# A change to a kernel

A Trainium2 kernel in Tile. Each change is traced through the code before it is run; then its result is given, and at the end why.

## The inputs

From the reference program:

~~~python
D_MODEL = 1024
BATCH = 1
SEQ = 512
DEPTH = 1
DEC_BATCH = 8
DEC_SEQ = 8
PAST_LEN = 2048
PAGE_SIZE = 128
N_HEADS = 8
N_KV_HEADS = 2
HEAD_DIM = 64
Q_GROUP = N_HEADS // N_KV_HEADS
WINDOW = 128
ATT_WIDTH = N_HEADS * HEAD_DIM
KV_WIDTH = N_KV_HEADS * HEAD_DIM
CHUNK = 128
SGU_WIDTH = D_MODEL // 2
SGU_GROUPS = 4
SGU_GROUP_DIM = SGU_WIDTH // SGU_GROUPS
N_BRANCH = 2
SPLITS = (ATT_WIDTH,
          ATT_WIDTH + KV_WIDTH,
          ATT_WIDTH + 2 * KV_WIDTH,
          ATT_WIDTH + 2 * KV_WIDTH + SGU_WIDTH,
          ATT_WIDTH + 2 * KV_WIDTH + 2 * SGU_WIDTH,
          ATT_WIDTH + 2 * KV_WIDTH + 2 * SGU_WIDTH + D_MODEL)
IN_WIDTH = ATT_WIDTH + 2 * KV_WIDTH + 2 * SGU_WIDTH + N_BRANCH * D_MODEL
PEER_HEADS = 8
PEER_N_KEYS = 128
PEER_N_EXPERTS = PEER_N_KEYS * PEER_N_KEYS
PEER_TOPK = 16
PEER_QDIM = 256
PEER_HALF = PEER_QDIM // 2
PEER_BLOCK = 256
PLE_DIM = 256
EPS = 1e-6
NEG_INF = -1e30
kernel_name = "hybrid_swa_sgu_peer_decoder_step"
~~~

The reference program's inputs, by name, type and shape:

~~~text
x_prompt: float32 [1, 512, 1024]
x_sample: float32 [8, 8, 1024]
cache_k: float32 [1, 8, 128, 2, 64]
cache_v: float32 [1, 8, 128, 2, 64]
p_prompt: float32 [1, 1, 512, 256]
p_sample: float32 [1, 8, 8, 256]
attn_norm_g: float32 [1, 1024]
w_in: float32 [1, 1024, 3840]
q_norm_g: float32 [1, 64]
k_norm_g: float32 [1, 64]
attn_sinks: float32 [1, 8]
sgu_norm_g: float32 [1, 512]
sgu_norm_b: float32 [1, 512]
sgu_w: float32 [1, 4, 128, 128]
sgu_b: float32 [1, 4, 128]
w_branch_a: float32 [1, 512, 1024]
w_branch_b: float32 [1, 512, 1024]
w_out: float32 [1, 1024, 1024]
ffn_norm_g: float32 [1, 1024]
peer_w_q: float32 [1, 1024, 2048]
peer_sub_keys: float32 [1, 8, 2, 128, 128]
peer_u: float32 [1, 16384, 1024]
peer_v: float32 [1, 16384, 1024]
ple_norm_g: float32 [1, 1024]
w_ple: float32 [1, 256, 1024]
w_ple_gate: float32 [1, 1024, 1024]
~~~

## The kernel

This version passes the check below. Parts that the changes do not touch are left out, as marked.

~~~python
from contextlib import ExitStack
import concourse.bass as bass
import concourse.tile as tile
from concourse import mybir
from concourse._compat import with_exitstack
F32 = mybir.dt.float32
F32R = mybir.dt.float32r
BF16 = mybir.dt.bfloat16
U32 = mybir.dt.uint32
AF = mybir.ActivationFunctionType
ALU = mybir.AluOpType
AX = mybir.AxisListType
PSUM = bass.MemoryType.PSUM
DRAM = bass.MemoryType.DRAM
P = 128
D = 1024
NT = 576
NB = 384
NA = 320
ND0 = NT - NB
KC = 8
NS = 64
NJ = 128
# ... lines 24 to 34 stand in the diff
@with_exitstack
def tile_decoder_step(ctx: ExitStack, tc: tile.TileContext, a, o):
    nc = tc.nc
    V, A, T, G, S = nc.vector, nc.scalar, nc.tensor, nc.gpsimd, nc.sync
    def pool(stack, name, bufs, side="left", **kw):
        return stack.enter_context(tc.tile_pool(name=name, bufs=bufs, side=side, reuse_waits="tile", **kw))
    const = pool(ctx, "const", 1)
    wp = pool(ctx, "wp", 2)
    dr = ctx.enter_context(tc.tile_pool(name="dr", bufs=1, space=DRAM))
    psM = ctx.enter_context(tc.tile_pool(name="psM", bufs=2, space=PSUM))
    def cload(name, shape):
        t = const.tile(shape, F32, name="c_" + name)
        S.dma_start(t, a[name])
        return t
# ... lines 49 to 51 left out
    def load_block(src, shape=(P, KC, P)):
        raw = wp.tile(list(shape), F32, name="w_raw", bufs=4)
        S.dma_start(raw, src)
        hi = wp.tile(list(shape), F32R, name="w_hi", bufs=3)
        lo = wp.tile(list(shape), F32R, name="w_lo", bufs=3)
        with tc.high_priority(offset=1000):
            split(raw, hi, lo)
        return hi, lo
    mark_pe = [None]
    def tform(ps, w, x, wk=0, nk=KC):
        n, i = 3 * nk, 0
        for k in range(nk):
            for wi, xi in ((0, 0), (0, 1), (1, 0)):
                mark_pe[0] = T.matmul(ps, lhsT=w[wi][:, wk + k, :], rhs=x[xi][k], start=i == 0,
                                      stop=i == n - 1)
                i += 1
    def after(ins, earlier):
        tc.add_manual_dep(ins.ins, earlier.ins.name, mybir.DependencyInfo(
            mybir.DependencyClass.NoSync, mybir.DependencyReason.DATA), reason="pace")
    def mm():
        return psM.tile([P, 512], F32, name="mm")
    eps = const.tile([P, 3], F32, name="eps")
    V.memset(eps[:, 0:1], EPS)
    V.memset(eps[:, 1:2], 64.0 * EPS)
    ones = const.tile([P, P], F32, name="ones")
# ... lines 77 to 94 stand in the diff
        def __init__(g, c0, tiles, blocks, slots, name):
            g.c0, g.tiles, g.blocks = c0, tiles, blocks
            g.n = sum(r for _, r in tiles)
            g.cols = slice(c0, c0 + g.n)
            g.samp = tiles[0][1] == NS
            g.slots, g.nm = slots, name
        def f4(g, dt=F32):
            return g.slots.tile([P, 4, g.n], dt, name=g.nm)
        def f8(g, dt=F32):
# ... lines 104 to 113 stand in the diff
        out(ps)
    def sumsq(g):
        tot = e1.tile([P, NA], F32, name="rstd", bufs=1)[:, :g.n]
        def add(k, x):
            sq = g.tt() if k else tot
            A.activation(sq, x, AF.Square)
            if k:
                V.tensor_tensor(tot, tot, sq, op=ALU.add)
            if k == KC - 1:
                A.activation(eps[:, 2:3], sq[:, 0:1], AF.Sqrt)
        return tot, add
    def normed(g, x, tot, gcol, hi, lo, keep=None):
        ps = bank("sc")
        nt = len(g.tiles)
        for i, (c, r) in enumerate(g.tiles):
            T.matmul(ps[:r, i:i + 1], lhsT=tot[:, c:c + r], rhs=ones[:, 0:1], start=True, stop=True)
        rs = e1.tile([P, 3], F32, name="rs", bufs=1)
        for r, c in ((NS, slice(0, 1)), (P, slice(1, nt))) if g.samp else ((P, slice(0, nt)),):
            A.activation(rs[:r, c], ps[:r, c], AF.Sqrt, scale=1.0 / D, bias=eps[:r, 0:1])
            V.reciprocal(rs[:r, c], rs[:r, c])
        rstd = bank("sc")[:, :g.n]
        for i, (c, r) in enumerate(g.tiles):
            dg = e1.tile([P, P], F32, name="pw", bufs=3)
            A.activation(dg[:r, :r], ident[:r, :r], AF.Copy, scale=rs[:r, i:i + 1])
            T.matmul(rstd[:, c:c + r], lhsT=ones[:r, :], rhs=dg[:r, :r], start=True, stop=True)
        for k in range(KC):
            xn_ = g.tt()
            V.scalar_tensor_tensor(xn_, x[k], vecs[:, gcol + k:gcol + k + 1], rstd, op0=ALU.mult, op1=ALU.mult)
# ... lines 142 to 169 stand in the diff
        V.tensor_tensor(mx, mx, sink, op=ALU.max)
        es = e2.tile([P, 4], F32, name="es")
        V.tensor_sub(es, sink, mx)
        nm = e2.tile([P, 4], F32, name="nm")
        V.tensor_scalar(nm, mx, -1.0, None, op0=ALU.mult)
        A.activation(es, es, AF.Exp)
        sm = e2.tile([P, 4], F32, name="sm")
        for i in range(4):
            A.activation(s[:, i, :nk], s[:, i, :nk], AF.Exp, bias=nm[:, i:i + 1],
                         accum_out=sm[:, i:i + 1])
        V.tensor_tensor(sm, sm, es, op=ALU.add)
        V.reciprocal(sm, sm)
        for i in range(4):
            V.tensor_scalar(s[:, i, :nk], s[:, i, :nk], sm[:, i:i + 1], None, op0=ALU.mult)
    def q_sums(g, h, sq):
        for i, b in enumerate(g.blocks):
            c0 = (i * 4 + h) * 2
            T.matmul(g.pq[:, c0:c0 + 2], lhsT=sq[:, g.lc(b):g.lc(b) + P], rhs=cs["bo2"], start=True, stop=True)
        if g.samp:
# ... lines 189 to 208 stand in the diff
        A.activation(rk, pk, AF.Sqrt, scale=1.0 / 64, bias=eps[:, 0:1])
        V.reciprocal(rk, rk)
        V.scalar_tensor_tensor(kT[:, g.cols], kraw, vecs[:, 17:18], rk, op0=ALU.mult, op1=ALU.mult)
        if g.samp:
# ... lines 213 to 246 stand in the diff
        pr = slice(kv * 64, kv * 64 + 64)
        qc = slice(g.lc(b), g.lc(b) + P)
        s = e2.tile([P, 4, 256], F32, name="s", bufs=3)
        for gg in range(2):
            sps = bank("sc").rearrange("p (b c) -> p b c", b=2)
            for h in (2 * gg, 2 * gg + 1):
                T.matmul(sps[:, h % 2, :nk], lhsT=g.qT[pr, h, qc], rhs=kT[pr, kc0:kc0 + nk],
                         start=True, stop=True)
            for h in (2 * gg, 2 * gg + 1):
                V.scalar_tensor_tensor(s[:, h, :nk], sps[:, h % 2, :nk], g.rq[:, b - g.blocks[0], h, kv:kv + 1],
                                       biasp[:, kv * 4 + h, 256 - nk:], op0=ALU.mult, op1=ALU.add)
        softmax(s, nk, cs["sink_p"][:, kv * 4:kv * 4 + 4])
        return s
    def values_p(g, b, kv, s, pvs):
# ... lines 261 to 263 left out
        for j in range(nk // P):
            pt = bank("pt")
# ... lines 266 to 289 left out
    def values_s(g, s):
        pT = e2.tile([P, 512], F32, name="pT")
        pt = bank("pt")
# ... lines 293 to 296 left out
        pt = bank("pt")
# ... lines 298 to 310 left out
        for u in range(2):
            pview = pvs[:, u * P:(u + 1) * P].rearrange("p (b g t) -> p g b t", b=4, g=4)
            cols = slice(u * 32, (u + 1) * 32)
            A.activation(g.qT[:, :, cols].rearrange("p g (b t) -> p g b t", b=4), pview, AF.Copy)
    def attention(g):
        nb = len(g.blocks)
        q_sums(g, *g.prev)
        g.rq = e2.tile([P, nb, 4, 2], F32, name="rq", bufs=1)
        A.activation(g.rq.rearrange("p n g k -> p (n g k)"), g.pq[:, :nb * 8], AF.Sqrt, bias=eps[:, 1:2])
        V.reciprocal(g.rq, g.rq)
        items = [(b, kv) for b in g.blocks for kv in range(2)]
        if g.samp:
            for u in range(2):
                T.matmul(g.pq[:, 32 + 2 * u:34 + 2 * u], lhsT=g.qsq[:, u].rearrange("p b g t -> p (b g t)"),
                         rhs=cs["bo2"], start=True, stop=True)
            g.rqs = e2.tile([P, 2, 2], F32, name="rqs", bufs=1)
            A.activation(g.rqs.rearrange("p u k -> p (u k)"), g.pq[:, 32:36], AF.Sqrt, bias=eps[:, 1:2])
            V.reciprocal(g.rqs, g.rqs)
            yield
            s = scores_s(g)
        yield
        nxt = scores_p(g, *items[0])
        if g.samp:
            values_s(g, s)
        for i, (b, kv) in enumerate(items):
            yield
            s = nxt
            if i + 1 < len(items):
                nxt = scores_p(g, *items[i + 1])
# ... lines 340 to 359 stand in the diff
            cols = slice(c, c + r)
            pt = bank("pt")
            for h in range(4):
                T.transpose(out=pt[:r, h * P:(h + 1) * P], in_=g.svT[:, h, cols], identity=ident)
            st = e2.tile([P, 6], F32, name="bst")
            V.bn_stats(st[:r], pt[:r])
            mv = e2.tile([P, 2], F32, name="bmv")
            V.bn_aggr(mv[:r], st[:r])
            rs = e2.tile([P, 1], F32, name="brs")
            A.activation(rs[:r], mv[:r, 1:2], AF.Sqrt, bias=eps[:r, 0:1])
            V.reciprocal(rs[:r], rs[:r])
            vn = e2.tile([P, 512], F32, name="vn", bufs=1)
            V.tensor_scalar(vn[:r], pt[:r], mv[:r, 0:1], rs[:r], op0=ALU.subtract, op1=ALU.mult)
            V.tensor_tensor(vn[:r], vn[:r], lng[:r, 0:512], op=ALU.mult)
            V.tensor_tensor(vn[:r], vn[:r], lng[:r, 512:], op=ALU.add)
            if samp:
                S.dma_start(o["vn"][P:], vn[:NS])
            elif g.c0 + c == NT - P:
                S.dma_start(o["vn"][0:P], vn)
            yield
            pm = bank("sc")
            pmv = pm[:, :4 * r].rearrange("p (g t) -> p g t", g=4)
            for h in range(4):
                T.matmul(pmv[:, h, :], lhsT=vn[:r, h * P:(h + 1) * P],
                         rhs=wmS[:, h, :] if samp else wmT[:, h, :], start=True, stop=True)
# ... lines 385 to 393 stand in the diff
            pt = e1.tile([P, 2, P], F32, name="pw", bufs=3)
            S.dma_start(pt[:, :, :r], a["pT"][:, :, c0:c0 + r])
            ph, pl = (e1.tile([P, 2, P], F32R, name="pw", bufs=3) for _ in range(2))
            split(pt[:, :, :r], ph[:, :, :r], pl[:, :, :r])
            for hh in range(2):
                ps = bank("pv")
                i = 0
                for k in range(2):
                    for xi, wi in ((ph, 0), (ph, 1), (pl, 0)):
                        T.matmul(ps[:r], lhsT=xi[:, k, :r], rhs=wl_[k][wi][:, hh * 512:(hh + 1) * 512],
                                 start=i == 0, stop=i == 5)
                        i += 1
# ... lines 406 to 440 stand in the diff
        for c in range(KC):
            w = load_block(a["w_br"][c])
            for i, (x, k0_) in enumerate(((ahl, 0), (mhl, 4))):
                sg = g.sgs[2 * c + i]
                joint(g, w, x, lambda ps: V.tensor_tensor(sg, sg, ps, op=ALU.mult), k0_, 4)
            gsum = g.tt()
            V.tensor_tensor(gsum, g.sgs[2 * c], g.sgs[2 * c + 1], op=ALU.add)
            if c % 4 == 0:
                h4 = [g.f4(F32R), g.f4(F32R)]
            for h, t in zip(g.hs, h4):
                h.append(t[:, c % 4, :])
            split(gsum, g.hs[0][c], g.hs[1][c])
            each(c)
    def out_proj(g, dcols, each=lambda c: None):
        x1 = g.f8()
        tot, add = sumsq(g)
        for c in range(KC):
            w = load_block(a["w_out"][c])
            xc = g.tt()
            S.dma_start(xc, a["xT"][c][:, g.cols])
            joint(g, w, g.hs, lambda ps: V.tensor_tensor(x1[c], ps, xc, op=ALU.add))
            src = slice(ND0 - g.c0, g.n) if g.samp else slice(0, g.n)
            S.dma_start(x1d[c][:, dcols], x1[c][:, src])
            if c:
                add(c - 1, x1[c - 1])
# ... lines 466 to 488 stand in the diff
    for c0, r in tilesA:
        acc_t = gp.tile([P, D], F32, name="acc")
        if r == NS:
            V.memset(acc_t[NS:], 0.0)
        for hh in range(2):
            pt = bank("pt")
            for k in range(4):
# ... lines 496 to 533 stand in the diff
        for i, b in enumerate(g.blocks):
            T.matmul(ps[:, i * P:(i + 1) * P], lhsT=qp[:, g.lc(b):g.lc(b) + P], rhs=sk, start=True, stop=True)
        if g.samp:
            if h < 4:
                scs[0] = bank("pv")[:, 0:P]
            T.matmul(scs[0][h // 4 * NS:(h // 4 + 1) * NS], lhsT=qp[:, 0:NS], rhs=sk, start=True, stop=True)
        A.activation(sc, ps[:, :2 * P].rearrange("p (t n) -> p t n", t=2), AF.Copy)
        todo = [(b + 1, h, sc[:, i, :]) for i, b in enumerate(g.blocks)]
        if g.samp and h >= 4:
            ss_ = tq.tile([P, P], F32, name="scs")
            A.activation(ss_, scs[0], AF.Copy)
            todo.insert(0, (0, h - 4, ss_))
        for ti, h_, src in todo:
# ... lines 547 to 553 left out
    def keys(g, x, each=lambda i: None):
        prev = None
        for i in range(16):
            h, c = i // 4 + i % 2 * 4, i // 2 % 2
            w = load_block(a["peer_wq"][2 * h + c])
            sk = tq.tile([P, P], F32, name="sk")
            S.dma_start(sk, a["sub_kT"][2 * h + c])
            qp = tq.tile([P, NA], F32, name="qp")[:, :g.n]
            joint(g, w, x, lambda ps: A.activation(qp, ps, AF.Copy))
            each(i)
            if prev:
                key_scores(g, *prev)
            prev = (h, c, qp, sk)
        key_scores(g, *prev)
# ... lines 568 to 572 left out
        def new(name, shape, dt=BF16, pl=None, **kw):
# ... lines 574 to 631 left out
        V.tensor_tensor(flat(ge), flat(posp), tab(0), op=ALU.is_ge)
# ... lines 633 to 642 left out
        V.tensor_reduce(den, gt, axis=AX.X, op=ALU.add)
# ... lines 644 to 647 left out
        V.tensor_tensor(flat(eq), flat(bbp), tab(2), op=ALU.is_equal)
# ... lines 649 to 659 left out
    steps, mark, done = [], [None], [0]
    def gather(n, after_):
        mark[0] = after_
        for _ in range(n if steps else 0):
            if done[0] >= 2 * NS and len(ixs) < 2:
                return
            next(steps[0], None)
            done[0] += 1
# ... lines 668 to 674 left out
    def gather_steps():
        for ti, ns in ((0, NS), (1, P)):
# ... lines 677 to 685 left out
            for s in range(ns):
                row_ = gather_row(a["peer_v"], ixs[ti][:, s:s + 1])
                V.scalar_tensor_tensor(accs[ti], row_, wts[:, s:s + 1], accs[ti], op0=ALU.mult, op1=ALU.add)
                yield
    credit = [0.0]
    def pay(x):
        credit[0] += x
        n = int(credit[0])
        credit[0] -= n
        gather(n, mark_pe[0])
    ewT = []
    def make_ew(e0, e1_, gtf):
# ... lines 698 to 730 stand in the diff
        iota = cs["iota"]
        gs = gsp.tile([P, NJ, TB], F32, name="gs")
        for t4 in range(0, TB, 4):
            pt = psB.tile([P, 512], F32, name=("sc", "pt", "pv")[t4 // 4 % 3])
            oa = gsp.tile([P, 4, P], F32, name="oa", bufs=2)
            ob = gsp.tile([P, 4, P], F32, name="ob", bufs=2)
            c = t0 + t4
            if t4 % 8 == 0:
                for t in range(4):
                    A.activation(oa[:, t, :], iota, AF.Abs, bias=ew[:, 0, c + t:c + t + 1])
                    A.activation(oa[:, t, :], oa[:, t, :], AF.Relu, scale=ew[:, 4, c + t:c + t + 1],
                                 bias=ew[:, 2, c + t:c + t + 1])
                V.tensor_tensor(ob, iota[:, None, :].to_broadcast([P, 4, P]),
                                ew[:, 1, c:c + 4][:, :, None].to_broadcast([P, 4, P]), op=ALU.is_equal)
            else:
                V.tensor_tensor(oa, iota[:, None, :].to_broadcast([P, 4, P]),
                                ew[:, 3, c:c + 4][:, :, None].to_broadcast([P, 4, P]), op=ALU.is_equal)
                for t in range(4):
                    V.tensor_scalar(ob[:, t, :], iota, ew[:, 1, c + t:c + t + 1], ew[:, 2, c + t:c + t + 1],
                                    op0=ALU.is_equal, op1=ALU.mult)
            for t in range(4):
                T.matmul(pt[:, t * P:(t + 1) * P], lhsT=oa[:, t, :], rhs=ob[:, t, :], start=True, stop=True)
# ... lines 753 to 818 stand in the diff
    pv_view = a["peer_v"].rearrange("(j i) d -> j i d", j=NJ)
    def add_x1(c):
        x1c = d2.tile([P, NB], F32, name="x1c")
        S.dma_start(x1c, x1d[c])
        for t in range(3):
            T.matmul(oacc[t][c // 4][:, (c % 4) * P:(c % 4 + 1) * P], lhsT=x1c[:, t * P:(t + 1) * P], rhs=ident,
                     start=False, stop=False)
    def tail_norm(x2, ss, r, xn3, xh, xl, bank):
        A.activation(ss[:r], ss[:r], AF.Sqrt, scale=1.0 / D, bias=eps[:r, 0:1])
        V.reciprocal(ss[:r], ss[:r])
        V.scalar_tensor_tensor(xn3[:r], x2[:r], ss[:r], pg[:r], op0=ALU.mult, op1=ALU.mult)
        for hh in range(2):
            ps = bank()[:, :4 * r].rearrange("p (k t) -> p k t", k=4)
            for k in range(4):
                T.transpose(out=ps[:, k, :], in_=xn3[:r, (hh * 4 + k) * P:(hh * 4 + k + 1) * P],
                            identity=ident[:r, :r])
# ... lines 835 to 844 left out
        for hh in range(2):
# ... lines 846 to 850 left out
    def tail_A(ti, w_pg):
        r = tilesA[ti][1]
        if r == NS:
            x2 = gp.tile([P, D], F32, name="xr")
            for hh in range(2):
                ps = mm()
                T.matmul(ps[:r], lhsT=cs["ident2"], rhs=accs[ti][:, hh * 512:(hh + 1) * 512], start=True, stop=True)
                A.activation(x2[:r, hh * 512:(hh + 1) * 512], ps[:r], AF.Copy)
        else:
            x2 = accs[ti]
        xn3 = row()
        ss = gp.tile([P, 1], F32, name="ss")
        A.activation(eps[:, 2:3], eps[:, 0:1], AF.Sqrt)
        A.activation(xn3[:r], x2[:r], AF.Square, accum_out=ss[:r])
        xh, xl = row((P, KC, P), F32R), row((P, KC, P), F32R)
        tail_norm(x2, ss, r, xn3, xh, xl, mm)
        ps = [mm(), mm()]
        for k in range(KC):
            yield
            tail_gate(k, w_pg(k), xh, xl, r, ps)
        A.activation(eps[:, 2:3], eps[:, 0:1], AF.Sigmoid)
        tail_out(x2, r, TILES[ti][0], ps, row(), row())
    def w_gate(k):
        return load_block(a["w_pg"][k], (P, D))
    held = []
    def stage2(t, j, wh, wl, vh, vl):
        ts = slice(t * P, (t + 1) * P)
        for wi, vi, last in ((wh, vh, 0), (wh, vl, 0), (wl, vh, 1)):
# ... lines 879 to 904 stand in the diff
        wl = d2.tile([P, NB], F32R, name="wl")
        split(wf, wh, wl)
        held.append((j, wh, wl, *vw))
        if j != NJ - 2:
            for t in range(3):
# ... lines 910 to 921 stand in the diff
    for t in range(3):
        x2 = tw.tile([P, D], F32, name="x2")
        xn3 = tw.tile([P, D], F32, name="xn3")
        xh, xl = (tw.tile([P, KC, P], F32R, name=nm) for nm in ("xh", "xl"))
        ss = tw.tile([P, 2], F32, name="ss")
        for hh in range(2):
            hs = slice(hh * 512, (hh + 1) * 512)
            A.activation(xn3[:, hs], oacc[t][hh], AF.Square, accum_out=ss[:, hh:hh + 1])
            V.tensor_copy(x2[:, hs], oacc[t][hh])
        V.tensor_tensor(ss[:, 0:1], ss[:, 0:1], ss[:, 1:2], op=ALU.add)
        tail_norm(x2, ss[:, 0:1], P, xn3, xh, xl, mm)
        xs.append((x2, xh, xl, [psC.tile([P, 512], F32, name="oacc") for _ in range(2)]))
# ... lines 934 to 944 stand in the diff
    r = {}
    x = np.concatenate([i["x_sample"].reshape(64, D), i["x_prompt"].reshape(512, D)], 0)
    r["xT"] = x.T.reshape(KC, P, NT)
    def blocks(w):
        n = w.shape[1] // P
        return w.reshape(-1, P, n, P).transpose(2, 1, 0, 3)
    w = i["w_in"][0]
    wq = w[:, :512].reshape(D, 2, 4, 64).transpose(0, 2, 1, 3).reshape(D, 512)
    r["w_in"] = np.concatenate([blocks(v) for v in (
        w[:, 512:640], w[:, 640:768], wq, w[:, 1280:1792], w[:, 768:1280], w[:, 1792:])], 0)
    wa = i["w_branch_a"][0].reshape(2, 4, 64, D).transpose(1, 0, 2, 3).reshape(512, D)
    r["w_br"] = blocks(np.concatenate([wa, i["w_branch_b"][0]], 0))
# ... lines 957 to 976 left out
    r["sgu_wS"] = np.tile(sw[:, :8, :8].transpose(2, 0, 1), (8, 1, 8))
# ... lines 978 to 985 left out
    r["ident2"] = np.tile(np.eye(NS, dtype=f), (2, 1))
# ... lines 987 to 997 left out
    row = np.arange(P)
# ... lines 999 to 1031 left out
~~~

## The check

Each version is built for the chip and then run in the instruction-level simulator with its race detector on. The run must end, and the outputs must be finite and agree with the reference within bounds. A version can fail by a data race, a semaphore race, a deadlock, NaN or inf, wrong values, a read of memory that it has not written, or a refusal by the build. The simulator fills memory that was never written with NaN and refuses most reads of bytes that still belong to an earlier tile. Tile gives a tile its slot at its first write; tiles of one tag take their slots in the order in which the code first writes them, while other ready work may be reordered; a deadlock over slots is found when the kernel is built. The race detector takes semaphore waits and drains, with what follows from them, as order. Queue order serves between TensorE's matmuls and transposes, except in the row-tile case below; on another engine it does not order a compute instruction's write after an earlier compute instruction's read, whatever the distance. It also counts as data races, when nothing orders them, two engines on one PSUM bank and 32-partition quadrant, reads included; two matmuls from different row tiles of one tiling mode into one bank and quadrant; and two Pool instructions in which different Q7 cores both read or both write the same 16 partitions, the cores being counted from each operand's start partition. A wait on an engine's compute instruction covers its earlier compute instructions. Most reads of SBUF or PSUM bytes last written under another tensor's name are refused, padding included.

## Change 1, to the kernel above

~~~diff
--- before.py
+++ after.py
@@ -24,11 +24,18 @@
 TB = 16
 JB = 8
 NTB = NB // TB
-TAIL0 = 112
-RING_S = 24
-RING_L = 21
-RING = RING_S + RING_L
-PAY_F, PAY_1, PAY_G, PAY_2 = 0.4, 0.5, 1.5, (2.2, 2.6)
+GP = [0.5, 0.0, 1.5]
+G2 = (1.3, 1.5, 1.7)
+G3 = 3.0
+NSP = 27
+NAS = 12
+GT = (2.0, 3.5)
+PAY_F = 0.5
+TAIL0 = 119
+TBK = 9
+S1_END = 6
+RING = 36
+S1_PRE = 33
 TILES = [(0, 64), (64, 128), (192, 128), (320, 128), (448, 128)]
 EPS = 1e-6
 STARTS = [0, 16, 24, 29, 33, 36, 38, 40, 42, 43, 44, 45, 46, 47, 48, 49]
@@ -77,18 +84,23 @@
     V.memset(ones, 1.0)
     x1d = dr.tile([KC, P, NB], F32, name="x1d")
     pld = dr.tile([NT, D], F32, name="pld")
-    xnd = dr.tile([2 * KC, P, P], F32, name="xnd")
+    ad = dr.tile([NSP, P, NB], F32, name="ad")
     gd = dr.tile([NB // TB, P, NJ, TB], F32, name="gd")
     psBs = ExitStack()
     psB = psBs.enter_context(tc.tile_pool(name="psB", bufs=2, space=PSUM))
-    frs, c4s, e2s = ExitStack(), ExitStack(), ExitStack()
-    kvp = pool(frs, "kvp", 1, "right")
-    pb = pool(frs, "pb", 11, "right")
-    e1 = pool(frs, "e1", 2, "right")
-    c4 = pool(c4s, "c4", 11, "right")
-    kT = kvp.tile([P, NT], F32, name="kT")
-    vt = kvp.tile([P, 5, P], F32, name="vt")
-    biasp = kvp.tile([P, 8, 256], BF16, name="b8")
+    e1s, cBs, cAs, e2s = ExitStack(), ExitStack(), ExitStack(), ExitStack()
+    xp = pool(ctx, "xp", 4, "right")
+    e1 = pool(e1s, "e1", 2, "right")
+    cB = pool(cBs, "cB", 7, "right")
+    cA = pool(cAs, "cA", 7, "right")
+    e2 = pool(e2s, "e2", 2, "right")
+    kT = e2.tile([P, NT], F32, name="kT", bufs=1)
+    vt = e2.tile([P, 5, P], F32, name="vt", bufs=1)
+    def x4():
+        return xp.tile([P, 4, NT], F32R, name="x4")
+    def x8():
+        t = [[x4(), x4()] for _ in range(2)]
+        return [[q[k // 4][:, k % 4, :] for k in range(KC)] for q in t]
     def bank(tag):
         return psB.tile([P, 512], F32, name=tag)
     class Group:
@@ -104,10 +116,11 @@
             t = [g.f4(dt), g.f4(dt)]
             return [t[k // 4][:, k % 4, :] for k in range(KC)]
         def tt(g):
-            return e1.tile([P, NA], F32, name="t", bufs=4)[:, :g.n]
+            return e1.tile([P, NA], F32, name="t", bufs=7)[:, :g.n]
         def lc(g, b):
             return NS + b * P - g.c0
-    ga_, gb_ = Group(0, TILES[:3], (0, 1), c4, "c4"), Group(NA, [(c - NA, r) for c, r in TILES[3:]], (2, 3), pb, "pb")
+    ga_, gb_ = Group(0, TILES[:3], (0, 1), cA, "cA"), Group(NA, [(c - NA, r) for c, r in TILES[3:]], (2, 3), cB, "cB")
+    groups = (ga_, gb_)
     def joint(g, w, x, out, wk=0, nk=KC):
         ps = mm()[:, :g.n]
         tform(ps, w, x, wk, nk)
@@ -142,28 +155,29 @@
             split(xn_, hi[k], lo[k])
             if keep is not None:
                 keep(k, xn_)
-    def front_norm(g):
-        xT = g.f8()
+    cs = {}
+    cst = const.tile([P, 3, 16], BF16, name="cst")
+    xTs = []
+    for g in groups:
+        xTs.append(g.f8())
         for k in range(KC):
-            S.dma_start(xT[k], a["xT"][k][:, g.cols])
-        return xT
-    def front_xn(g, xT):
-        g.xn = (g.f8(F32R), g.f8(F32R))
+            S.dma_start(xTs[-1][k], a["xT"][k][:, g.cols])
+        if g.samp:
+            vecs = cload("vecs", [P, 18])
+            ident = cload("ident", [P, P])
+    xn = x8()
+    for g, xT in zip(groups, xTs):
+        g.xn = [[t[:, g.cols] for t in x] for x in xn]
         tot, add = sumsq(g)
         for k in range(KC):
             add(k, xT[k])
         normed(g, xT, tot, 0, *g.xn)
-    def w_chunk(g, c, out):
-        joint(g, load_block(a["w_in"][c]), g.xn, out)
-    cs = {}
-    cst = const.tile([P, 3, 16], BF16, name="cst")
-    xT_a = front_norm(ga_)
-    vecs = cload("vecs", [P, 18])
-    ident = cload("ident", [P, P])
-    e2 = pool(e2s, "e2", 2, "right")
-    front_xn(ga_, xT_a)
     ga_.qs = e2.tile([P, 2, 4, 4, 8], F32, name="qs", bufs=1)
     ga_.qsq = e2.tile([P, 2, 4, 4, 8], F32, name="qsq", bufs=1)
+    def w_chunk(c, out):
+        w = load_block(a["w_in"][c])
+        for g in groups:
+            joint(g, w, g.xn, lambda ps: out(g, ps))
     def softmax(s, nk, sink):
         mx = e2.tile([P, 4], F32, name="mx")
         V.tensor_reduce(mx, s[:, :, :nk], axis=AX.X, op=ALU.max)
@@ -189,20 +203,7 @@
             A.activation(g.qsq[:, :, :, h, :], sq[:, 0:NS].rearrange("p (u b t) -> p u b t", u=2, b=4), AF.Copy)
             A.activation(g.qs[:, :, :, h, :], g.qT[:, h, 0:NS].rearrange("p (u b t) -> p u b t", u=2, b=4),
                          AF.Copy)
-    def qkv_chunks(g):
-        kraw, vTr = g.tt(), g.tt()
-        w_chunk(g, 0, lambda ps: A.activation(kraw, ps, AF.Copy))
-        if g.samp:
-            c = {}
-            for name, shape in (("blockones", [P, P]), ("bo2", [P, 2]), ("ident2", [P, NS]), ("sink_p", [P, 8]),
-                                ("sink_s", [P, 4]), ("trilT", [P, P]), ("maskS", [NS, NS]), ("tabs", [P, 48]),
-                                ("iota", [P, P])):
-                c[name] = cload(name, shape)
-            cs.update(c)
-            V.tensor_copy(cst.rearrange("p a b -> p (a b)"), c["tabs"])
-        ksq = g.tt()
-        A.activation(ksq, kraw, AF.Square)
-        w_chunk(g, 1, lambda ps: A.activation(vTr, ps, AF.Copy))
+    def key_norm(g, kraw, ksq):
         rk = e1.tile([P, NA], F32, name="rstd", bufs=1)[:, :g.n]
         pk = bank("pv")[:, :g.n]
         T.matmul(pk, lhsT=cs["blockones"], rhs=ksq, start=True, stop=True)
@@ -213,34 +214,59 @@
             S.dma_start(o["k"][:, P:], kT[:, 0:NS])
         else:
             S.dma_start(o["k"][:, 0:P], kT[:, NT - P:])
+    def value_rows(g, vTr):
+        pv = bank("pt")
+        for i, b in enumerate(g.blocks):
+            T.transpose(out=pv[:, i * P:(i + 1) * P], in_=vTr[:, g.lc(b):g.lc(b) + P], identity=ident)
+        b0 = g.blocks[0]
+        A.activation(vt[:, b0 + 1:b0 + 3, :], pv[:, 0:2 * P].rearrange("p (t c) -> p t c", t=2), AF.Copy)
+        if g.samp:
+            pv = bank("pt")
+            T.transpose(out=pv[:NS, 0:P], in_=vTr[:, 0:NS], identity=ident)
+            A.activation(vt[:NS, 0, :], pv[:NS, 0:P], AF.Copy)
+            S.dma_start(o["v"][P:], vt[:NS, 0, :])
+        else:
+            S.dma_start(o["v"][0:P], vt[:, 4, :])
+    raws = {g: (g.tt(), g.tt()) for g in groups}
+    w_chunk(0, lambda g, ps: A.activation(raws[g][0], ps, AF.Copy))
+    for name, shape in (("blockones", [P, P]), ("bo2", [P, 2]), ("ident2", [P, NS]), ("sink_p", [P, 8]),
+                        ("sink_s", [P, 4]), ("trilT", [P, P]), ("maskS", [NS, NS]), ("tabs", [P, 48]),
+                        ("iota", [P, P])):
+        cs[name] = cload(name, shape)
+    V.tensor_copy(cst.rearrange("p a b -> p (a b)"), cs["tabs"])
+    ksqs = []
+    for g in groups:
+        ksq = g.tt()
+        A.activation(ksq, raws[g][0], AF.Square)
+        ksqs.append(ksq)
+    w_chunk(1, lambda g, ps: A.activation(raws[g][1], ps, AF.Copy))
+    for g, ksq in zip(groups, ksqs):
+        key_norm(g, raws[g][0], ksq)
+    for g in groups:
         g.qT = g.f4()
         g.pq = bank("sc")
-        g.prev = None
-        for h in range(4):
-            sq = g.tt()
-            def q_out(ps):
-                A.activation(g.qT[:, h, :], ps, AF.Copy, scale=vecs[:, 16:17])
-                A.activation(sq, ps, AF.Square)
-            w_chunk(g, 2 + h, q_out)
+    for h in range(4):
+        sqs = {g: g.tt() for g in groups}
+        def q_out(g, ps):
+            A.activation(g.qT[:, h, :], ps, AF.Copy, scale=vecs[:, 16:17])
+            A.activation(sqs[g], ps, AF.Square)
+        w_chunk(2 + h, q_out)
+        for g in groups:
             if h == 0:
-                pv = bank("pt")
-                for i, b in enumerate(g.blocks):
-                    T.transpose(out=pv[:, i * P:(i + 1) * P], in_=vTr[:, g.lc(b):g.lc(b) + P], identity=ident)
-                b0 = g.blocks[0]
-                A.activation(vt[:, b0 + 1:b0 + 3, :], pv[:, 0:2 * P].rearrange("p (t c) -> p t c", t=2), AF.Copy)
-                if g.samp:
-                    pv = bank("pt")
-                    T.transpose(out=pv[:NS, 0:P], in_=vTr[:, 0:NS], identity=ident)
-                    A.activation(vt[:NS, 0, :], pv[:NS, 0:P], AF.Copy)
-                    S.dma_start(o["v"][P:], vt[:NS, 0, :])
-                else:
-                    S.dma_start(o["v"][0:P], vt[:, 4, :])
+                value_rows(g, raws[g][1])
             else:
                 q_sums(g, *g.prev)
-            g.prev = (h, sq)
-        if g.samp:
-            V.tensor_copy(biasp[:, 0, 0:1], kraw[:, 0:1])
-            G.dma_start(biasp, a["bias_p"])
+            g.prev = (h, sqs[g])
+    biasp = e2.tile([P, 8, 256], BF16, name="b8", bufs=1)
+    V.tensor_copy(biasp[:, 0, 0:1], kT[:, 0:1])
+    G.dma_start(biasp, a["bias_p"])
+    ga_.biass = e2.tile([P, 4, 192], BF16, name="b4", bufs=1)
+    V.tensor_copy(ga_.biass[:, 0, 0:1], kT[:, 0:1])
+    G.dma_start(ga_.biass, a["bias_s"])
+    ga_.ckT = e2.tile([P, 8, P], F32, name="ld4")
+    S.dma_start(ga_.ckT, a["cache_kT"])
+    ga_.cv = e2.tile([P, 8, P], F32, name="ld4")
+    S.dma_start(ga_.cv, a["cache_v"])
     def scores_p(g, b, kv):
         nk = 256 if b else P
         kc0 = NS + (b - 1 if b else 0) * P
@@ -340,20 +366,19 @@
             if kv == 0:
                 pvs = bank("pv")
             values_p(g, b, kv, s, pvs)
-    def sgu(g):
-        lng = e2.tile([P, 1024], F32, name="ld4", bufs=2 if g.samp else 1)
+    def sgu_load():
+        lng = e2.tile([P, 1024], F32, name="ld4")
         S.dma_start(lng, a["sgu_gb"])
         sgb = e2.tile([P, 4, 192], F32, name="sgb", bufs=1)
         S.dma_start(sgb, a["sgu_b"])
         wmT = e2.tile([P, 4, P], F32, name="wmT", bufs=1)
         S.dma_start(wmT, a["sgu_wT"])
         V.tensor_tensor(wmT, wmT, cs["trilT"][:, None, :].to_broadcast([P, 4, P]), op=ALU.mult)
-        if g.samp:
-            wmS = e2.tile([NS, 4, NS], F32, name="wmS", bufs=1)
-            S.dma_start(wmS, a["sgu_wS"])
-            V.tensor_tensor(wmS, wmS, cs["maskS"][:, None, :].to_broadcast([NS, 4, NS]), op=ALU.mult)
-        while not g.su_ready:
-            yield
+        wmS = e2.tile([NS, 4, NS], F32, name="wmS", bufs=1)
+        S.dma_start(wmS, a["sgu_wS"])
+        V.tensor_tensor(wmS, wmS, cs["maskS"][:, None, :].to_broadcast([NS, 4, NS]), op=ALU.mult)
+        return lng, sgb, wmT, wmS
+    def sgu(g, lng, sgb, wmT, wmS):
         for c, r in reversed(g.tiles):
             yield
             samp = r == NS
@@ -385,9 +410,12 @@
             m = e2.tile([P, 4, P], F32, name="m", bufs=1)
             V.tensor_tensor(m[:, :, :r], pmv, sgb[:, :, P:] if samp else sgb[:, :, 0:P], op=ALU.add)
             V.tensor_tensor(g.suT[:, :, cols], m[:, :, :r], g.suT[:, :, cols], op=ALU.mult)
-    def side(g):
-        yield from attention(g)
-        yield from sgu(g)
+    def side():
+        for g in groups:
+            yield from attention(g)
+        loads = sgu_load()
+        for g in groups:
+            yield from sgu(g, *loads)
     def ple(tiles):
         wl_ = [load_block(a["w_ple"][k], (P, D)) for k in range(2)]
         for c0, r in tiles:
@@ -406,35 +434,30 @@
                 st = e1.tile([P, 512], F32, name="st")
                 A.activation(st[:r], ps[:r], AF.Copy)
                 S.dma_start(pld[c0:c0 + r, hh * 512:(hh + 1) * 512], st[:r])
-    def gate_chunks(g, each):
+    for g in groups:
         g.svT, g.suT = g.f4(), g.f4()
-        g.su_ready = False
-        g.sgs, sg4 = [], []
-        work = side(g)
-        for i in range(24):
-            if i < 8:
-                t, h = (g.svT, g.suT)[i // 4], i % 4
-                w_chunk(g, 6 + i, lambda ps: A.activation(t[:, h, :], ps, AF.Gelu_apprx_tanh))
-            else:
-                g.su_ready = True
-                c, br = divmod(i - 8, 2)
+        g.sgs, g.sg4 = [], []
+    work = side()
+    for i in range(24):
+        if i < 8:
+            h = i % 4
+            w_chunk(6 + i, lambda g, ps: A.activation((g.svT, g.suT)[i // 4][:, h, :], ps, AF.Gelu_apprx_tanh))
+        else:
+            c, br = divmod(i - 8, 2)
+            for g in groups:
                 if (i - 8) % 4 == 0:
-                    sg4.append(g.f4())
-                sg = sg4[-1][:, (i - 8) % 4, :]
-                w_chunk(g, 14 + 8 * br + c, lambda ps: A.activation(sg, ps, AF.Sigmoid))
-                g.sgs.append(sg)
-            next(work, None)
-            each(i)
-        for _ in work:
-            pass
-    def branches(g, pl, each=lambda c: None):
-        ah, al, mh, ml = (g.f4(F32R) for _ in range(4))
+                    g.sg4.append(g.f4())
+                g.sgs.append(g.sg4[-1][:, (i - 8) % 4, :])
+            w_chunk(14 + 8 * br + c, lambda g, ps: A.activation(g.sgs[-1], ps, AF.Sigmoid))
+        next(work, None)
+    for _ in work:
+        pass
+    def branches(g, ab, each=lambda c: None):
+        ah, al, mh, ml = (ab.tile([P, 4, g.n], F32R, name="ab") for _ in range(4))
         for h in range(4):
             split(g.qT[:, h, :], ah[:, h, :], al[:, h, :])
         for h in range(4):
             split(g.suT[:, h, :], mh[:, h, :], ml[:, h, :])
-        if pl:
-            ple(pl)
         ahl = [[t[:, h, :] for h in range(4)] for t in (ah, al)]
         mhl = [[t[:, h, :] for h in range(4)] for t in (mh, ml)]
         g.hs = ([], [])
@@ -466,23 +489,12 @@
             each(c)
         add(KC - 1, x1[KC - 1])
         return x1, tot
-    qkv_chunks(ga_)
-    ga_.biass = e2.tile([P, 4, 192], BF16, name="b4", bufs=1)
-    V.tensor_copy(ga_.biass[:, 0, 0:1], kT[:, 0:1])
-    G.dma_start(ga_.biass, a["bias_s"])
-    ga_.ckT = e2.tile([P, 8, P], F32, name="ld4")
-    S.dma_start(ga_.ckT, a["cache_kT"])
-    ga_.cv = e2.tile([P, 8, P], F32, name="ld4")
-    S.dma_start(ga_.cv, a["cache_v"])
-    xT_b = []
-    gate_chunks(ga_, lambda i: xT_b.extend(front_norm(gb_)) if i == 16 else None)
     e2s.close()
-    branches(ga_, TILES[:3])
+    abBs, abAs = ExitStack(), ExitStack()
+    abB, abA = pool(abBs, "abB", 4, "right"), pool(abAs, "abA", 4, "right")
+    branches(ga_, abA)
+    abAs.close()
     gp = pool(ctx, "gp", 2)
-    rowp = pool(ctx, "rowp", 4)
-    def row(shape=(P, D), dt=F32):
-        return rowp.tile(list(shape), dt, name="row")
-    front_xn(gb_, xT_b)
     x1, tot = out_proj(ga_, slice(0, P))
     accs, xrs, ixs, gts = [], [], [], []
     tilesA = TILES[:2]
@@ -496,38 +508,37 @@
                 T.transpose(out=pt[:r, k * P:(k + 1) * P], in_=x1[hh * 4 + k][:, c0:c0 + r], identity=ident)
             A.activation(acc_t[:r, hh * 512:(hh + 1) * 512], pt[:r], AF.Copy)
         accs.append(acc_t)
-    xk, xd = row((P, KC, P)), row((P, KC, 2, NS))
+    xk, xd = (cA.tile([P, 4 * NA], F32, name="cA")[:, :D] for _ in range(2))
+    xk, xd = xk.rearrange("p (k t) -> p k t", k=KC), xd.rearrange("p (k u t) -> p k u t", k=KC, u=2)
     def keep(k, xn_):
         A.activation(xk[:, k, :], xn_[:, NS:NS + P], AF.Copy)
         A.activation(xd[:, k], xn_[:, 0:NS][:, None, :].to_broadcast([P, 2, NS]), AF.Copy)
-    xa6 = [pb.tile([P, 3, NA], F32R, name="pb") for _ in range(6)]
-    xa = [[xa6[(hl * KC + k) // 3][:, (hl * KC + k) % 3, :] for k in range(KC)] for hl in range(2)]
-    normed(ga_, x1, tot, 8, *xa, keep=keep)
-    for i, t in enumerate(xa6):
-        n = min(3, 2 * KC - 3 * i)
-        S.dma_start(xnd[3 * i:3 * i + n].rearrange("k p t -> p k t"), t[:, :n, ND0:].bitcast(F32))
-    c4s.close()
-    qkv_chunks(gb_)
-    ep = pool(ctx, "ep", 1)
+    xn2 = x8()
+    normed(ga_, x1, tot, 8, *[[t[:, ga_.cols] for t in x] for x in xn2], keep=keep)
+    for src in (xd.rearrange("p k u t -> p k (u t)"), xk):
+        xr_t = gp.tile([P, D], F32, name="xr")
+        for hh in range(2):
+            pt = bank("pt")
+            for k in range(4):
+                T.transpose(out=pt[:, k * P:(k + 1) * P], in_=src[:, hh * 4 + k, :], identity=ident)
+            A.activation(xr_t[:, hh * 512:(hh + 1) * 512], pt, AF.Copy)
+        xrs.append(xr_t)
+    branches(gb_, abB)
+    abBs.close()
+    cAs.close()
+    rowp = pool(ctx, "rowp", 4)
+    def row(shape=(P, D), dt=F32):
+        return rowp.tile(list(shape), dt, name="row")
     tks, tqs = ExitStack(), ExitStack()
     tk = pool(tks, "tk", 1)
     tq = pool(tqs, "tq", 2, "right")
-    def make_xr():
-        for src in (xd.rearrange("p k u t -> p k (u t)"), xk):
-            xr_t = gp.tile([P, D], F32, name="xr")
-            for hh in range(2):
-                pt = bank("pt")
-                for k in range(4):
-                    T.transpose(out=pt[:, k * P:(k + 1) * P], in_=src[:, hh * 4 + k, :], identity=ident)
-                A.activation(xr_t[:, hh * 512:(hh + 1) * 512], pt, AF.Copy)
-            xrs.append(xr_t)
     top, tix = {}, {}
     scs = [None]
     NH = (4, 8, 8, 8, 8)
     def top_tiles(tis):
         for ti in tis:
-            top[ti] = tk.tile([P, 2, 8, 16], F32, name="top%d" % (ti % 3), bufs=1)
-            tix[ti] = tk.tile([P, 2, 8, 16], U32, name="tix%d" % (ti % 3), bufs=1)
+            top[ti] = tk.tile([P, 2, 8, 16], F32, name="top", bufs=5)
+            tix[ti] = tk.tile([P, 2, 8, 16], U32, name="tix", bufs=5)
     def key_scores(g, h, c, qp, sk):
         ps = bank("sc")
         sc = tq.tile([P, 2, P], F32, name="sc")
@@ -698,33 +709,33 @@
         pt = bank("pt")
         for q, src in enumerate((e1_, gtf, e0)):
             T.transpose(out=pt[:, q * P:(q + 1) * P], in_=src, identity=ident)
-        ew = (ep2 if ewT else ep).tile([P, 5, P], F32, name="ew")
+        ew = ep.tile([P, 5, P], F32, name="ew")
         A.activation(ew[:, 1:4, :], pt[:, 0:3 * P].rearrange("p (a b) -> p a b", a=3), AF.Copy)
         A.activation(ew[:, 0, :], pt[:, 2 * P:3 * P], AF.Copy, scale=-1.0)
         A.activation(ew[:, 4, :], pt[:, P:2 * P], AF.Copy, scale=-1.0)
         ewT.append(ew)
-    top_tiles((0, 1, 2))
-    keys(ga_, xa, lambda i: make_xr() if i == 1 else None)
-    tqs.close()
-    e2s = ExitStack()
-    e2 = pool(e2s, "e2b", 2, "right")
     def rest(tis):
         for ti in tis:
             yield from retrieve(ti, ti < 2)
             yield
-    look = rest((0, 1, 2))
-    def each_b(i):
+    top_tiles(range(5))
+    look = rest(range(3))
+    keys(ga_, [[t[:, ga_.cols] for t in x] for x in xn2])
+    def each_o(c):
         next(look, None)
         pay(PAY_F)
-    gate_chunks(gb_, each_b)
-    for _ in look:
-        pass
-    e2s.close()
-    tks.close()
-    xp2 = pool(ctx, "xp2", 1)
+    x1, tot = out_proj(gb_, slice(P, NB), each_o)
+    ple(TILES)
+    normed(gb_, x1, tot, 8, *[[t[:, gb_.cols] for t in x] for x in xn2])
+    tqs.close()
+    cBs.close()
+    e1s.close()
+    aS = pool(ctx, "aS", NAS, "right")
     gss = ExitStack()
-    gsp = pool(gss, "gsp", 2)
-    ep2 = pool(gss, "ep2", 2)
+    ep = pool(gss, "ep", 3, "right")
+    gsp = pool(gss, "gsp", 2, "right")
+    tqs = ExitStack()
+    tq = pool(tqs, "tq", 2, "right")
     def build_g(tb):
         ti, t0 = divmod(tb * TB, P)
         ew = ewT[ti]
@@ -753,66 +764,61 @@
             A.activation(gs[:, :, t4:t4 + 4].rearrange("p j t -> p t j"),
                          pt.rearrange("p (t j) -> p t j", t=4), AF.Copy)
         S.dma_start(gd[tb], gs)
-    branches(gb_, TILES[3:], lambda c: pay(PAY_F))
-    def each_o(c):
-        if c % 2:
-            build_g(c // 2)
+    def each_k(i):
+        next(look, None)
         pay(PAY_F)
-    x1, tot = out_proj(gb_, slice(P, NB), each_o)
-    xdn = xp2.tile([P, 2, KC, NB], F32R, name="xdn")
-    S.dma_start(xdn[:, :, :, 0:P].rearrange("p h k t -> p (h k) t").bitcast(F32), xnd.rearrange("k p t -> p k t"))
-    xb = [[xdn[:, hl, k, :] for k in range(KC)] for hl in range(2)]
-    normed(gb_, x1, tot, 8, *[[t[:, P:] for t in x] for x in xb])
-    frs.close()
-    ds = ExitStack()
-    aS = pool(ds, "aS", RING_S, "right")
-    tk = pool(tks, "tkb", 1, "right")
-    tq = pool(tqs, "tqb", 2, "right")
-    top_tiles((3, 4))
-    def each_k(i):
-        if i % 4 == 3:
-            build_g(4 + i // 4)
-        pay(PAY_F)
-    keys(gb_, [[t[:, P:] for t in x] for x in xb], each_k)
+    keys(gb_, [[t[:, gb_.cols] for t in x] for x in xn2], each_k)
+    for _ in look:
+        pass
+    look = rest((3, 4))
+    tqs.close()
+    xb = [[t[:, ND0:] for t in x] for x in xn2]
     acts = {}
     acp = []
     j1 = 0
+    nlive = 0
+    phase = [0]
     def stage1():
-        nonlocal j1
+        nonlocal j1, nlive
         j = j1
         j1 += 1
         w = load_block(a["peer_uT"][j])
         ps = mm()[:, :NB]
         tform(ps, w, xb)
-        if j % RING < RING_S:
+        if j >= NSP:
+            nlive += 1
+        if j < NSP or (nlive - 1) % RING < NAS:
             act = aS.tile([P, NB], F32, name="aS")
         else:
             act = acp[0].tile([P, NB], F32, name="aL")
         A.activation(act, ps, AF.Gelu_apprx_tanh)
         acts[j] = act
-    tqs.close()
-    look = rest((3, 4))
-    while len(acts) < RING_S:
-        stage1()
-        pay(PAY_1)
-        if j1 % 2 == 0 and len(ewT) < 3:
-            next(look, None)
-        if len(ewT) == 3:
-            break
-    for _ in look:
-        pass
-    tks.close()
-    acp.append(pool(ds, "aL", RING_L, "right"))
-    n0 = j1
-    for tb in range(8, NTB):
-        goal = n0 + (RING - 1 - n0) * (tb - 7) // (NTB - 8)
+        if j < NSP:
+            S.dma_start(ad[j], act)
+        pay(GP[phase[0]])
+    ds = ExitStack()
+    phase[0] = 1
+    for tb in range(NTB):
+        if tb == TBK:
+            for _ in look:
+                pass
+            tks.close()
+            acp.append(pool(ds, "aL", RING - NAS))
+        if tb < TBK:
+            goal = (tb + 1) * S1_PRE // TBK
+        else:
+            goal = S1_PRE + (tb - TBK + 1) * (NSP + RING - 1 - S1_END - S1_PRE) // (NTB - TBK)
         while len(acts) < goal:
             stage1()
+            next(look, None)
         build_g(tb)
-        pay(PAY_G)
+        pay(GT[tb >= TBK] if tb < 22 else 0)
+    while nlive < RING - 1:
+        stage1()
     gss.close()
-    d2 = pool(ds, "d2", 2)
-    gsl_p = pool(ds, "gsl", 2)
+    d2 = pool(ds, "d2", 2, "right")
+    gsl_p = pool(ds, "gsl", 2, "right")
+    phase[0] = 2
     psBs.close()
     psC = ctx.enter_context(tc.tile_pool(name="psC", bufs=6, space=PSUM, reuse_waits="tile"))
     oacc = [[psC.tile([P, 512], F32, name="oacc") for _ in range(2)] for _ in range(3)]
@@ -879,26 +885,26 @@
             for hh in range(2):
                 mark_pe[0] = T.matmul(oacc[t][hh], lhsT=wi[:, ts], rhs=vi[:, hh * 512:(hh + 1) * 512],
                                       start=j == 0 and last == 0 and vi is vh, stop=j == NJ - 1 and last == 1)
-    tailA = []
+    ws = []
+    tailA = tail_A(0, lambda k: ws[k])
     for j in range(NJ):
-        if j1 < NJ:
+        if j > NSP and j1 < NJ:
             stage1()
-        pay(PAY_2[j1 == NJ])
+        pay(G2[0] if j <= NSP else G2[1] if j1 < NJ else G2[2])
         if j == TAIL0:
-            gather(1000, mark_pe[0])
+            gather(max(0, P - done[0]), mark_pe[0])
             pg = gp.tile([P, D], F32, name="xr")
             S.dma_start(pg, a["ple_g"])
-            tailA.extend((tail_A(0, w_gate), tail_A(1, w_gate)))
-        if j >= TAIL0:
-            for _ in range(2):
-                if tailA and next(tailA[0], 1) == 1:
-                    tailA.pop(0)
+            next(tailA)
         if j % JB == 0:
             gsl = gsl_p.tile([P, NTB, JB, TB], F32, name="gs")
             S.dma_start(gsl.rearrange("p b j t -> p b (j t)"),
                         gd[:, :, j:j + JB, :].rearrange("b p j t -> p b (j t)"))
         vw = load_block(pv_view[j], (P, D))
         wf = acts.pop(j)
+        if j < NSP:
+            wf = d2.tile([P, NB], F32, name="x1c")
+            S.dma_start(wf, ad[j])
         wfv = wf.rearrange("p (b t) -> p b t", t=TB)
         V.tensor_tensor(wfv, wfv, gsl[:, :, j % JB, :], op=ALU.mult)
         wh = d2.tile([P, NB], F32R, name="wh")
@@ -910,12 +916,8 @@
                 for hj in held:
                     stage2(t, *hj)
             held.clear()
-        if 16 <= j < 16 + KC:
-            add_x1(j - 16)
-    for g_ in tailA:
-        for _ in g_:
-            pass
-    ws = []
+        if NSP <= j < NSP + KC:
+            add_x1(j - NSP)
     ds.close()
     tw = pool(ctx, "tw", 3, "right")
     xs = []
@@ -934,11 +936,16 @@
     for k in range(KC + 2):
         if k < KC:
             ws.append(w_gate(k))
+            next(tailA, None)
         if k >= 2:
             for x2, xh, xl, ps in xs:
                 tail_gate(k - 2, ws[k - 2], xh, xl, P, ps)
+        pay(G3)
     for t, (x2, xh, xl, ps) in enumerate(xs):
         tail_out(x2, P, TILES[2 + t][0], ps, tw.tile([P, D], F32, name="xn3"), tw.tile([P, D], F32, name="pl"))
+    gather(1000, mark_pe[0])
+    for _ in tail_A(1, w_gate):
+        pass
 def _layout(i):
     import numpy as np
     f = np.float32
~~~

### Trace

1. Hunks in order.
 - Constants: `NSP = 27`, `NAS = 12`, `RING = 36`, `TBK`, `S1_PRE`, pay rates.
 - `xnd` becomes `ad` (DRAM, 27 blocks); new stacks; `xp` with 4 `x4` slots; `cA`, `cB` with 7 slots each; `t` goes from 4 to 7 slots.
 - Both groups run through each `w_in` chunk; q/k/v, attention and SGU are rewritten over `groups`.
 - `branches` takes an `ab` pool; `xk`, `xd` move to `cA`; `xn2 = x8()`.
 - `top`, `tix` get 5 slots; `ew` gets 3; `look` advances in `out_proj`, `keys` and `stage1`.
 - `stage1` spills blocks below 27 to `ad`; the ring follows `nlive`.
 - `tail_A(0)` shares `ws`; `tail_A(1)` runs last.

2. `xp`: `xn` fills four slots, `xn2` reuses them. The first `xn2` write is in `normed(ga_, x1, ...)`, after the last `xn` read, the chunk at `i` = 23. Groups write columns 0:320 and 320:576, and `xb` reads 192:576, so all read bytes are written.

3. `cA`, 7 slots: `xT` 2, `qT`, `svT`, `suT`, `sg4` 4. That is 9, but `xT` dies in the first `normed`, so 7 are live. In `branches`, `qT` and `suT` die after the split into `ab`, and `svT` after SGU; `h4` needs two at `c` = 0 and two at `c` = 4, when `sg4[0]` and `sg4[1]` are also dead. Live are then `hs` 4 plus `sg4` 2. `x1` needs two, with three free. `xk`, `xd` follow with `hs` dead. `cB` has the same demand less the last two. No cycle.

4. `t`, 7 slots: two `kraw`, two `ksq`, two `vTr` make 6 live. `sqs` at `h` = 0 takes the seventh and one freed by `key_norm`. Later at most two old and two new `sq` are live. The last `g.prev` of `gb_` waits through attention of `ga_`, where no printed line takes a `t`.

5. PSUM: `g.pq = bank("sc")` for both groups takes both `sc` slots. Does attention of `ga_` starve? `ga_.pq` is last read by the `rqs` activation, before `s = scores_s(g)`. `gb_.pq` stays, leaving one slot. `scores_p` fills one `sps`, and its two `scalar_tensor_tensor` reads release it before the next is needed. One free slot suffices for printed users, provided that slots are taken from what is free. The body of `scores_s` is left out, so its banks cannot be counted.

6. SGU reads `svT` and `suT`. Attention gives 6 yields for `ga_` (1+1+4) and 5 for `gb_`, so SGU starts no earlier than `i` = 11. Both tiles are written at `i` < 8. `sgu_load` takes a third `ld4` after `ckT` and `cv` are consumed.

7. Front space in bytes. `const` about 3,560; `wp` 40,960; `xp` 36,864; `e1` 8,960+1,280+32+3,072+4,096 = 17,440; `cB` 28,672; `cA` 35,840. `e2`: `kT` 2,304, `vt` 2,560, `qs` and `qsq` 2,048, biases 5,632, `ld4` 8,192, `s` 12,288, `pT` 4,096, `sgb` 3,072, `wmT` and `wmS` 3,072, `vn` and `m` 4,096, small ones about 560, so 47,920. Total about 211,260 against about 212,800, the roughly 208 KiB that the Trainium skill's SBUF page leaves after descriptor scratch. It fits by about 1.5 KiB on printed tiles. A further tag in the omitted lines would decide it.

8. Pool nesting on the right: `xp, e1, cB, cA, e2`; `e2` closes; `abB, abA` open; `abA`, `abB`, `cA` close; `tq` opens and closes; `cB`, `e1` close; `aS, ep, gsp, tq` follow; `tq`, then `gsp, ep` close. On the left `tk` is topmost when it closes, and `aL` replaces it. Every close is last-in-first-out.

9. `look` is suspended across `tqs.close()`, `cBs.close()` and `e1s.close()`. Could `retrieve` hold tiles there? Its body is mostly omitted. In the old code the first three ran with `tq` closed and the last two with `tq` and `e1` closed, so its tiles come from elsewhere, which `tk` and `gp` satisfy; both stay open. `make_ew` for tile 2 needs `ep`, opened after 8 `next` calls. The old code spread three retrievals over 24 calls, and 8+16 matches that; the yield count itself is unseen.

10. `build_g(8)` needs `ewT[1]`. By then `goal` is 33, giving 33 `next` calls on `rest((3, 4))`, ample at a similar yield rate. At `tb` = 9 the rest is drained before `tks.close()`.

11. Ring: `j` = 0..26 use `aS`, each released after `S.dma_start(ad[j], act)`. `j` = 27..38 are `nlive` 1..12 on `aS`; `j` = 39 is the first `aL`. Before `tb` = 9, `j1` is 33, so `acp[0]` exists in time. `nlive` reaches 35 at `j1` = 62. In the last loop `j` = 28 makes `nlive` 36, filling the 24th `aL`; `j` = 29 takes the slot of block 27, consumed by its split. Blocks below 27 return through `d2` tag `x1c` from `ad`, written whole. The Trainium skill's DMA page says a dependent DMA needs the first one's completion wait; `ad` is a Tile DRAM tile with tracked accesses, so that wait is generated.

12. `add_x1` moves to `j` = 27..34, after the `j` = 0 `start` on every `oacc` bank, and before the last stop. Its `start=False` adds onto set bits. Two `x1c` slots alternate.

13. `xr` tags: `xrs` 2, then `pg`, then `x2` of `tail_A(0)`. `x2` needs `xrs[1]` dead, which wants about 256 gathers. Counting to `j` = 119: about 8 + 63.5 + 36.4 + 99 + 97.5 + 45.9, near 350. Both earlier `xr` tiles are dead, and tile 0's 128 steps are done; `max(0, P - done[0])` adds none.

14. `tail_A(0)` stops at its first yield, before touching `ws`. Each `k` appends, then resumes with `ws[k]`; eight resumes finish it. `w_hi` and `w_lo` hold `k`, `k-1`, `k-2`: three slots. Its `mm` pair is first written at `k` = 0, after the three `tail_norm` users. `xh`, `xl` hold two of four `row` slots; gathers use the others one at a time. `gather(1000, ...)` finishes before `tail_A(1)` reads `accs[1]`.

15. Late space: `const` 3.5, `wp` 40, `xp` 36, `aS` 18, `gp` about 20, `rowp` 16, `aL` 36, `d2` 9, `gsl` 24 KiB, near 203. With `tw` 60 in place of `aL`, `d2`, `gsl` it is lower.

16. Weighing: no printed line gives a fault. The riskiest new access is the `ad` read-back into `x1c`, closed by the tracked `S.dma_start(ad[j], act)`. What remains is the narrow front space and the single free `sc` slot beside unseen code. The forecast is a pass.

Verdict before the run: it passes the check (chance of passing: 75 in 100).

### Result

The version passed the check.

## Why change 1 passed

A near version read memory that it had not written, or went out of bounds:

~~~text
RuntimeError: Attempt to read data for sbuf tensor top_3832 (id: 438) accessed memory that's potentially conflicting with
  - ab_3490 (line 456, id: 395)
~~~

From that version to this one:

~~~diff
--- before.py
+++ after.py
@@ -720,8 +720,8 @@
             yield
     top_tiles(range(5))
-    look = rest(range(5))
+    look = rest(range(3))
     keys(ga_, [[t[:, ga_.cols] for t in x] for x in xn2])
     def each_o(c):
-        next(look)
+        next(look, None)
         pay(PAY_F)
     x1, tot = out_proj(gb_, slice(P, NB), each_o)
@@ -766,7 +766,10 @@
         S.dma_start(gd[tb], gs)
     def each_k(i):
-        next(look)
+        next(look, None)
         pay(PAY_F)
     keys(gb_, [[t[:, gb_.cols] for t in x] for x in xn2], each_k)
+    for _ in look:
+        pass
+    look = rest((3, 4))
     tqs.close()
     xb = [[t[:, ND0:] for t in x] for x in xn2]
~~~

The place where the near version broke was the lookahead `look`, which interleaves `retrieve` with later work. `key_scores` takes tile `b + 1` from `g.blocks`, and tile 0 where `g.samp`, so `keys(ga_, ...)` covers tiles 0, 1, 2 and only `keys(gb_, ...)` covers tiles 3 and 4. All five `top` tiles are requested at once by `top_tiles(range(5))`, but that call writes nothing.

Here `look = rest(range(3))` limits the advances in `each_o` and `each_k` to tiles already scored. `next(look, None)` tolerates exhaustion. After `keys(gb_, ...)` the remainder is drained, and only then comes `look = rest((3, 4))`.

The near version made `look = rest(range(5))` before `keys(ga_, ...)` and advanced it 8 times in `out_proj` and up to 16 in `keys(gb_, ...)`. `retrieve` could so reach a group B tile before all of its scores existed, and read a `top` whose bytes last belonged to `ab`. The message names `top_3832` and `ab_3490`, not the tile index; tile 3 is likely. The deciding rule, that most reads of bytes still belonging to an earlier tile are refused, comes from the check and the message; the order comes from the code. The old kernel was protected alike: `rest((3, 4))` followed `keys(gb_, ...)`.

On a chip. No chip run of this version is shown, and a pass in the simulator leaves that open.

The trace in hindsight. The forecast was right. The trace never tested the deciding order. Step 9 asked where the tiles of `retrieve` live across pool closes, not who had written `top[3]` and `top[4]`; step 10 counted calls on `rest((3, 4))` without noting that it must follow `keys(gb_, ...)`. Step 16 named the `ad` read-back as riskiest; the near run failed at the lookahead instead. 

Steps 5, 7, 9, 10 and 13 rested partly on left-out lines: `scores_s`, unseen tags, the body and yields of `retrieve`, and the first half of `gather_steps`. The pass settles the narrow front space and the single free `sc` bank.

To carry over. When a generator that reads results is started earlier and advanced inside other loops, list for each item it may reach which calls write the parts of that item's tile that it reads, and check that the generator's range stops short of items for which those parts are not yet all written.
